# A change to a kernel

A Trainium2 kernel in raw Bass. Each change is traced through the code before it is run; then its result is given, and at the end why.

## The inputs

From the reference program:

~~~python
D_MODEL = 1024
BATCH = 1
SEQ = 512
DEPTH = 2
CONV_GROUPS = 8
CONV_GROUP_DIM = 64
CONV_DIM = CONV_GROUPS * CONV_GROUP_DIM
CONV_WIDTH = 3
GLA_HEADS = 4
GLA_DK = 64
GLA_DV = 128
GLA_RANK = 16
GLA_TAU = 16.0
GLA_CHUNK = 64
SWA_HEADS = 8
SWA_KV_HEADS = 2
SWA_HEAD_DIM = 64
SWA_WINDOW = 128
SWA_BLOCK = 128
ROPE_THETA = 500000.0
ROPE_DIM = SWA_HEAD_DIM // 4
N_BRANCHES = 3
BRANCH_WIDTH = 512
D_FF = 4 * D_MODEL
NORM_EPS = 1e-6
SPLITS = (CONV_DIM, CONV_DIM, CONV_DIM,
          GLA_HEADS * GLA_DK, GLA_HEADS * GLA_DK, GLA_HEADS * GLA_DV, GLA_HEADS * GLA_DV, GLA_RANK,
          SWA_HEADS * SWA_HEAD_DIM, SWA_KV_HEADS * SWA_HEAD_DIM, SWA_KV_HEADS * SWA_HEAD_DIM,
          N_BRANCHES * D_MODEL)
N_IN = sum(SPLITS)
kernel_name = "hybrid_conv_gla_swa_parallel_gated"
_drawn_inputs = setup_inputs
def setup_inputs(seed: int = 0) -> dict:
    key = jax.random.key(seed)
    ks = jax.random.split(key, 20)
    f32 = jnp.float32
    nrm = lambda k, shape, scale: jax.random.normal(k, shape, f32) * scale
    x = jax.random.normal(ks[0], (BATCH, SEQ, D_MODEL), f32)
    positions = jnp.broadcast_to(jnp.arange(SEQ, dtype=jnp.int32)[None, :], (BATCH, SEQ))
    return {
        "x": x,
        "positions": positions,
        "norm1_w": 1.0 + nrm(ks[1], (DEPTH, D_MODEL), 0.02),
        "w_in": nrm(ks[2], (DEPTH, D_MODEL, N_IN), D_MODEL ** -0.5),
        "conv_w": nrm(ks[3], (DEPTH, CONV_WIDTH, CONV_DIM), CONV_WIDTH ** -0.5),
        "conv_b": nrm(ks[4], (DEPTH, CONV_DIM), 0.02),
        "gla_wa2": nrm(ks[5], (DEPTH, GLA_RANK, GLA_HEADS * GLA_DK), GLA_RANK ** -0.5),
        "gla_ba": nrm(ks[6], (DEPTH, GLA_HEADS * GLA_DK), 0.1),
        "gla_onorm_w": 1.0 + nrm(ks[7], (DEPTH, GLA_DV), 0.02),
        "q_norm_w": 1.0 + nrm(ks[8], (DEPTH, SWA_HEAD_DIM), 0.02),
        "k_norm_w": 1.0 + nrm(ks[9], (DEPTH, SWA_HEAD_DIM), 0.02),
        "sinks": nrm(ks[10], (DEPTH, SWA_HEADS), 0.5),
        "w_branch": nrm(ks[11], (DEPTH, N_BRANCHES, BRANCH_WIDTH, D_MODEL), BRANCH_WIDTH ** -0.5),
        "w_o": nrm(ks[12], (DEPTH, D_MODEL, D_MODEL), D_MODEL ** -0.5),
        "norm2_w": 1.0 + nrm(ks[13], (DEPTH, D_MODEL), 0.02),
        "w_up": nrm(ks[14], (DEPTH, D_MODEL, D_FF), D_MODEL ** -0.5),
        "w_down": nrm(ks[15], (DEPTH, D_FF, D_MODEL), D_FF ** -0.5),
    }
def setup_inputs(seed=0):
    import zlib
    import numpy as np
    out = dict(_drawn_inputs(seed))
    spreads = {}
    factors = {'conv_b': 4.375,
     'gla_ba': 2.973,
     'gla_onorm_w': 6.801,
     'q_norm_w': 8.0,
     'k_norm_w': 8.0,
     'sinks': 56.848}
    for name, (base, spread) in spreads.items():
        noise = np.random.default_rng([zlib.crc32(name.encode()), seed]).standard_normal(out[name].shape)
        drawn = base * np.exp(spread * noise) if base else spread * noise
        out[name] = __import__('jax').numpy.asarray(drawn.astype(out[name].dtype))
    for name, factor in factors.items():
        out[name] = (out[name] * factor).astype(out[name].dtype)
    return out
~~~

## The kernel

This version passes the check below. Parts that the changes do not touch are left out, as marked.

~~~python
import concourse.bass as bass
from concourse import mybir
from contextlib import ExitStack
import numpy as np
D_MODEL, SEQ, DEPTH = 1024, 512, 2
P = 128
KT = D_MODEL // P
TT = SEQ // P
CONV_DIM, GLA_HEADS, GLA_DK, GLA_DV, GLA_RANK, GLA_CHUNK = 512, 4, 64, 128, 16, 64
SWA_HEADS, SWA_KV, SWA_DIM = 8, 2, 64
N_BRANCH, BRANCH_W, D_FF = 3, 512, 4096
BK = BRANCH_W // P
CHUNKS = SEQ // GLA_CHUNK
EPS = 1e-6
SIZES = dict(cx=CONV_DIM, cb=CONV_DIM, cc=CONV_DIM, gq=256, gk=256, gv=512, gr=512, ga=GLA_RANK,
             sq=512, sk=128, sv=128, gates=N_BRANCH * D_MODEL)
COL = {}
for _name, _n in SIZES.items():
    COL[_name] = sum(SIZES[x] for x in list(SIZES)[:len(COL)])
SLAB_COLS = 256
KVA_COLS = 256
QUARTERS = 4
SPLIT = 4
AHEAD = 3
TOKEN_KINDS = ("kva", "sq", "gv", "gr", "wa", "wb")
PRODUCTS = 7
PRODUCT = (0, 4, 5, 2, 3, 1, 6)
PLACE = [PRODUCT.index(i) for i in range(PRODUCTS)]
PAIRS = 2
PROJ = ([f"gq{i}" for i in range(2)] + [f"gk{i}" for i in range(2)]
        + [f"{kind}{i}" for kind in ("kva", "sq", "gv", "gr", "cx", "cc", "cb") for i in range(4)])
GATES = [f"{kind}{8 * g + 4 * half + i}" for g in range(N_BRANCH) for half in range(2)
         for kind in ("gate", "br") for i in range(4)]
W_O = [f"{kind}{i}" for kind in ("wa", "wb") for i in range(4)]
MLP = [u for q in range(QUARTERS) for u in [f"up{8 * q + i}" for i in range(8)]
       + [f"dn{14 * q + i}" for i in range(PRODUCTS * PAIRS)]]
LAYER = PROJ + GATES + W_O + MLP
UNIT = {u: i for i, u in enumerate(LAYER)}
UNITS = len(LAYER)
def step_of(word):
    return word.rstrip("0123456789"), int("0" + word[len(word.rstrip("0123456789")):])
def pieces_of(word):
    unit, _, some = word.partition(".")
    whole = range(TT) if step_of(unit)[0] in TOKEN_KINDS else range(2)
    return unit, [int(c) for c in some] if some else list(whole)
PE_ORDER = """gq0.0 gq1.0 UT0 gk0.0 UT1 gk1.0 UT2 UT3 NROW gq0.1 gq1.1 gk0.1 gk1.1 kva0 kva1 kva2 kva3 sq0.012 AT sq0.3 sq1.0 ZA
# ... lines 47 to 50 left out
ACT_ORDER = """+gk1 attz ss0 ss1 UT0 ss2 ss3 UT1 UT2 UT3 +kva0 +kva1 +kva2 +kva3 +sq0 +sq1 +sq2 kva0 kva1 kva2 kva3 +sq3 +gv0 ZA +gv1
# ... lines 52 to 55 left out
DVE_ORDER = """+gk1 UT0 RN UT1 UT2 UT3 +kva0 NROW gk0 +kva1 +kva2 gk1 +kva3 +sq0 +sq1 +sq2 kva0 kva1 kva2 kva3 +sq3 AT +gv0 ZA ZB
# ... lines 57 to 60 left out
PE_LATE = """wa0 wa1 wa2 wa3 wb0.01 V0 V1 V2 V3 wb0.23 wb1 wb2 wb3 up0.0 V4 V5 V6 V7 up1.0 up2.0 up3.0 up0.1 up1.1 up2.1 up3.1 up4
# ... lines 62 to 65 left out
ACT_LATE = """+wa3 +wb0 +wb1 +wb2 +wb3 V0 V1 V2 V3 +up0 +up1 +up2 sq0 sq1 +up3 sq2 V4 V5 V6 V7 sq3 +up4 rl0 hh0 +up5 rl1 +up6 rl2
# ... lines 67 to 74 left out
DVE_LATE = """+wa3 +wb0 +wb1 ra0 +wb2 ra1 ra2 ra3 +wb3 V0 V1 V2 V3 +up0 +up1 ta0 +up2 rb0 rb1 rb2 rb3 +up3 ta1 V4 V5 V6 V7 RM +up4
# ... lines 76 to 86 left out
SLAB = {}
# ... lines 88 to 95 left out
SLABS = len(set(SLAB.values()))
ACC_BANKS = {}
# ... lines 98 to 108 left out
    elif _kind in ("gq", "gk"):
# ... lines 110 to 112 left out
ACC_USE, ACC_USES = {}, [0] * 4
# ... lines 114 to 117 left out
TILE_OF = {}
# ... lines 119 to 121 left out
TILES = sum(len(ACC_BANKS[k]) - 1 for k in TILE_OF)
FILL = {}
def add_fills(layer, words):
    for word in words:
        FILL[layer, word] = len(FILL)
# ... lines 127 to 142 left out
X_DONE = sorted((max(PLACE[i] for i in products), row, half) for row, half, products in
                ((0, 0, (0, 1)), (0, 1, (0, 2, 3, 5)), (1, 1, (0, 2, 4, 3)), (1, 0, (0, 2, 4, 6))))
X_TILES = [(2 * _row + _t, _half) for _place in range(PRODUCTS) for _t in range(2)
           for _p, _row, _half in X_DONE if _p == _place]
X_RIGHT = max(n for n, (_, _half) in enumerate(X_TILES) if _half) + 1
PC = dict(cw=0, cb=12, ba=16, on=18, qn=19, kn=19 + SWA_DIM, sink=19 + 2 * SWA_DIM)
N_PARAMS = 19 + 2 * SWA_DIM + SWA_HEADS
ROPE_HALF = SWA_DIM // 4 // 2
CC = dict(ident=0, invf=128, ones=136, scan=137, swam=649)
N_CONST = 905
HEADS_Q = SWA_HEADS + SWA_KV
PARAM_DMAS = 3
TWO_PI = 6.283185307179586
PI_1, PI_2 = 6.28125, 0.001934051513671875
PI_3 = TWO_PI - PI_1 - PI_2
ROUND = 1.5 * 2.0 ** 23
def hybrid_trunk(nc, x, positions, params, w_in, gla_wa2, w_branch, w_o, w_up, w_down, norms, consts, gmask, out):
    f32, f32r, i32 = mybir.dt.float32, mybir.dt.float32r, mybir.dt.int32
    ALU, ACT, AX = mybir.AluOpType, mybir.ActivationFunctionType, mybir.AxisListType
    ctx = ExitStack()
    with ctx:
        TILE = 2048
        BASE = -(-nc.sbuf_base // 64) * 64
        def at(name, tile, shape, dt=f32, extra=0):
            return nc.alloc_sbuf_tensor_at(name, [P] + shape, dt, offset=BASE + tile * TILE + extra)
        x_tok = at("x_tokens", 0, [TT, D_MODEL])
        uh = at("uh", 8, [KT, SEQ], f32r)
        ul = at("ul", 16, [KT, SEQ], f32r)
        raw = [at(f"raw{i}", 24 + 4 * i, [KT, SLAB_COLS]) for i in range(2)]
# ... lines 172 to 179 left out
        S = at("gla_states", 48, [2, CHUNKS, P])
        gq = at("gla_q", 52, [2, SEQ])
# ... lines 182 to 202 left out
        T = [T3[:, i, :] for i in range(3)]
# ... lines 204 to 221 left out
        def after(name, shape, dt=f32):
            nonlocal o
            t = nc.alloc_sbuf_tensor_at(name, [P] + shape, dt, offset=BASE + o)
            o += -(-4 * int(np.prod(shape)) // 64) * 64
            return t
        cst = after("consts", [N_CONST])
# ... lines 228 to 252 left out
        invf = cst[:, CC["invf"]:CC["invf"] + ROPE_HALF]
        scanm = cst[:, CC["scan"]:CC["scan"] + SEQ]
        swam = cst[:, CC["swam"]:CC["swam"] + 2 * P]
        neg4, d4, sum4, es4, den4 = ([small[:, 8 * i + 4 * j:8 * i + 4 * j + 4] for j in range(2)] for i in range(5))
        m4, one_col, zero_col = small[:, 40:44], small[:, 45:46], small[:, 46:47]
        acc = [ctx.enter_context(nc.psum_tensor(f"acc{i}", [P, SEQ], f32)) for i in range(4)]
        bank = [ctx.enter_context(nc.psum_tensor(f"bank{i}", [P, SEQ], f32)) for i in range(4)]
        def sem(name):
            return ctx.enter_context(nc.semaphore(name))
        in_full, masks_full, pos_full, gm_full, nw_full, par_full, out_full = map(
            sem, "in_full masks_full pos_full gm_full nw_full par_full out_full".split())
        x_full = [sem(f"x_full{i}") for i in range(TT)]
        raw_full = [sem(f"raw_full{i}") for i in range(2)]
        raw_free = [sem(f"raw_free{i}") for i in range(2)]
        down_full = [sem(f"down_full{i}") for i in range(PAIRS)]
        down_free = [sem(f"down_free{i}") for i in range(PAIRS)]
        acc_free = [sem(f"acc_free{i}") for i in range(4)]
        bank_free = [sem(f"bank_free{i}") for i in range(4)]
        (par_free, hi_done, lo_done, unit_done, tile_done, bank_full, ready0, rs_ready, a_ready, ga_ready,
         z_biased, softplus_ready, b_ready, gla_exps, gla_qk, kva_read, sq_sq, sq_summed, v_ready, gr_tanh, rg_ready,
         kendT_ready, att_ready, states_ready, yo_sq, yo_summed, ytok_ready, gla_hi, ygla_ready, q_roped, qT_ready,
         conv_val, conv_hi, yconv_ready, pv_hi, yswa_ready, scores_ready, exps_ready, den_ready,
         probs_ready, pprev_ready, pcur_ready, gate_scaled, gate_ready, mixed_done, mx_hi, mx_ready, x_upd,
         x_summed, u_hi, u_ready, hid_val, hid_hi, hid_ready, sums_val, sums_hi, sums_ready, diff_val, diff_hi,
         diff_ready, b12_summed, b11_summed, b21_summed, b22_summed, folded, g1_ready, angle_ready, sines_ready) = map(sem, """
         par_free hi_done lo_done unit_done tile_done bank_full ready0 rs_ready a_ready ga_ready
         z_biased softplus_ready b_ready gla_exps gla_qk kva_read sq_sq sq_summed v_ready gr_tanh rg_ready
         kendT_ready att_ready states_ready yo_sq yo_summed ytok_ready gla_hi ygla_ready q_roped qT_ready
         conv_val conv_hi yconv_ready pv_hi yswa_ready scores_ready exps_ready den_ready
         probs_ready pprev_ready pcur_ready gate_scaled gate_ready mixed_done mx_hi mx_ready x_upd
         x_summed u_hi u_ready hid_val hid_hi hid_ready sums_val sums_hi sums_ready diff_val diff_hi
         diff_ready b12_summed b11_summed b21_summed b22_summed folded g1_ready angle_ready sines_ready""".split())
        UNIT_CREDIT = SPLIT
        def unit_at(l, u):
            return l * UNITS + UNIT[u]
        def ahead(l, u):
            n = unit_at(l, u) + AHEAD
            return (n // UNITS, LAYER[n % UNITS]) if n < DEPTH * UNITS else None
        def by_rows(u):
            kind, _ = step_of(u)
            return kind in TOKEN_KINDS or kind == "dn"
        def k_tiles(u):
            return BK if step_of(u)[0] == "br" else KT
        def slab_count(l, u):
            return (l * SLABS + SLAB[u]) // 2 + 1
        def slab_ends(u):
            kind, i = step_of(u)
            return i % 4 == 3 if kind == "br" else UNIT[u] % 2 == 1
        def down_block(i, pair):
            product, d = PRODUCT[i % PRODUCTS], down[pair]
            row, col = ((0, 0), (1, 0), (0, 0), (1, 1), (0, 1), (1, 1), (1, 0))[product]
            return d[:, :, row, col * SEQ:(col + 1) * SEQ]
        def raw_view(u):
            kind, i = step_of(u)
            if kind == "dn":
                return down_block(i // 2, i % 2)
            slot = SLAB[u] % 2
            if kind in TOKEN_KINDS:
                return (raw_kv if kind == "kva" else raw4)[slot][:, i % 2 * 2:i % 2 * 2 + 2, :]
            if kind == "br":
                return raw4[slot][:, :, i % 4 * P:i % 4 * P + P]
            return raw[slot][:, :, UNIT[u] % 2 * P:UNIT[u] % 2 * P + P]
        def split_view(high, u):
            if by_rows(u):
                w = (wh_rows if high else wl_rows)[UNIT[u] % SPLIT]
                return w[:, :, 0:KVA_COLS] if u.startswith("kva") else w[:]
            return (wh if high else wl)[UNIT[u] % SPLIT][:, 0:k_tiles(u), :]
        def split_ga(high, u):
            return (wh_rows if high else wl_rows)[UNIT[u] % SPLIT][:, :, KVA_COLS:KVA_COLS + GLA_RANK]
        def raw_ga_view(u):
            return raw_ga[:, UNIT[u] % 4 * 2:UNIT[u] % 4 * 2 + 2, :]
        def done(engine, l, u):
            engine.wait_ge(unit_done, unit_at(l, u) + 1 + UNIT_CREDIT)
            b = ACC_BANKS[u][0]
            return acc[b], acc_free[b]
        def tile_ready(engine, l, key, t):
            banks = ACC_BANKS[key]
            if t < len(banks) - 1:
                engine.wait_ge(tile_done, l * TILES + TILE_OF[key] + t + 1)
            elif len(banks) == TT:
                engine.wait_ge(unit_done, unit_at(l, key + "3") + 1 + UNIT_CREDIT)
            else:
                engine.wait_ge(unit_done, unit_at(l, f"dn{2 * int(key[1:]) + 1}") + 1 + UNIT_CREDIT)
            return acc[banks[t]], acc_free[banks[t]]
        def u_count(l, second, k):
            return (2 * l + second) * KT + (k if second else (k + KT // 2) % KT) + 1
        block = ctx.enter_context(nc.Block())
        @block.sync
        def _(sp):
            sp.dma_start(cst[:, 0:CC["scan"]], consts[:, 0:CC["scan"]]).then_inc(in_full, 16)
            for t in range(TT):
                sp.dma_start(x_tok[:, t, :], x[0, t * P:(t + 1) * P, :]).then_inc(x_full[t], 16)
            sp.dma_start(cst[:, CC["scan"]:], consts[:, CC["scan"]:]).then_inc(masks_full, 16)
            def load(l, u, source, into=None):
                slot = SLAB[u] % 2
                sp.wait_ge(raw_free[slot], slab_count(l, u))
                sp.dma_start(raw[slot][:] if into is None else into, source).then_inc(raw_full[slot], 16)
            def rows(w, l, first, k, col, n):
                return w[l, first:first + k * P, col:col + n].rearrange("(k p) n -> p k n", p=P)
            def project(l, u):
                kind, i = step_of(u)
                slot = SLAB[u] % 2
                if kind == "kva":
                    load(l, u, rows(w_in, l, i * 2 * P, BK, COL["sk"], KVA_COLS), raw_kv[slot][:])
                elif kind in TOKEN_KINDS:
                    load(l, u, rows(w_in, l, i * 2 * P, BK, COL[kind], 2 * SLAB_COLS), raw4[slot][:])
                else:
                    load(l, u, rows(w_in, l, 0, KT, COL[kind] + i * P, SLAB_COLS))
            for l in range(DEPTH):
                project(l, "gq0")
                sp.wait_ge(par_free, l + 1)
                sp.dma_start(raw_ga[:], rows(w_in, l, 0, KT, COL["ga"], GLA_RANK)).then_inc(par_full, 16)
                sp.dma_start(par[:], params[l]).then_inc(par_full, 16)
                sp.dma_start(wa2[:], gla_wa2[l]).then_inc(par_full, 16)
                for u in PROJ[2::2]:
                    project(l, u)
                for g in range(N_BRANCH):
                    for half in range(2):
                        first = 8 * g + 4 * half
                        for i in range(first, first + 4, 2):
                            load(l, f"gate{i}", rows(w_in, l, 0, KT, COL["gates"] + i * P, SLAB_COLS))
                        load(l, f"br{first}", w_branch[l, g, :, half * SEQ:(half + 1) * SEQ].rearrange(
                            "(k p) n -> p k n", p=P), raw4[SLAB[f"br{first}"] % 2][:])
                for u in W_O[::2]:
                    kind, i = step_of(u)
                    load(l, u, rows(w_o, l, i * 2 * P, BK, SEQ * (kind == "wb"), SEQ), raw4[SLAB[u] % 2][:])
                for q in range(QUARTERS):
                    for i in range(8 * q, 8 * q + 8, 2):
                        load(l, f"up{i}", rows(w_up, l, 0, KT, i * P, SLAB_COLS))
                        pair = i % 8 // 2 - 1
                        if pair in range(PAIRS):
                            sp.wait_ge(down_free[pair], l * QUARTERS + q + 1)
                            for k in range(2):
                                block = w_down[l, q * D_MODEL:(q + 1) * D_MODEL, :].rearrange("(h k p) n -> k p h n", h=2, p=P)
                                sp.dma_start(down[pair][:, k], block[2 * pair + k]).then_inc(down_full[pair], 16)
            for n in range(2 * TT):
                t, half = X_TILES[n]
                sp.wait_ge(x_upd, 16 * (DEPTH - 1) + 8 + n + 1)
                cols = slice(half * SEQ, (half + 1) * SEQ)
                sp.dma_start(out[0, t * P:(t + 1) * P, cols], x_tok[:, t, cols]).then_inc(out_full, 16)
            sp.wait_ge(out_full, 16 * 2 * TT)
        @block.tensor
        def _(pe):
            pe.sem_inc(unit_done, UNIT_CREDIT)
            pe.wait_ge(ready0, 1)
            def open_bank(l, name):
                f = FILL[l, name]
                pe.wait_ge(bank_free[f % 4], f // 4 + 1)
                return bank[f % 4]
            def open_acc(l, key, t=0):
                b = ACC_BANKS[key][t]
                pe.wait_ge(acc_free[b], l * ACC_USES[b] + ACC_USE[key, b])
                return acc[b]
            def unit(l, u, right, pieces=(0, 1), ready=None, ready_at=None, gate=None, back=False):
                n, slot, a = k_tiles(u), UNIT[u] % SPLIT, acc[ACC_BANKS[u][0]]
                order = [(k + n // 2) % n if back else k for k in range(n)]
                if 0 in pieces:
                    pe.wait_ge(lo_done, unit_at(l, u) + 1)
                    open_acc(l, u)
                if gate is not None:
                    gate()
                for at_k in range(n // 2 * pieces[0], n // 2 * (pieces[-1] + 1)):
                    k = order[at_k]
                    if ready is not None:
                        pe.wait_ge(ready, ready_at(k))
                    right_h, right_l = right(k)
                    nc.tensor.matmul(a[:], wh[slot][:, k, :], right_h, start=at_k == 0, stop=False)
                    nc.tensor.matmul(a[:], wh[slot][:, k, :], right_l, start=False, stop=False)
                    last = nc.tensor.matmul(a[:], wl[slot][:, k, :], right_h, start=False, stop=at_k == n - 1)
                if 1 in pieces:
                    last.then_inc(unit_done, 1)
            def token_unit(l, u, left_h, left_l, tiles=range(TT), ready=None, ready_at=None):
# ... lines 425 to 427 left out
                if tiles[0] == 0:
                    pe.wait_ge(lo_done, unit_at(l, u) + 1)
                    if ready is not None:
                        pe.wait_ge(ready, ready_at(2 * part + 1))
# ... lines 432 to 445 left out
            def product(l, u, tiles):
# ... lines 447 to 449 left out
                if tiles[0] == 0:
                    pe.wait_ge(lo_done, unit_at(l, u) + 1)
                    ready, first = ((hid_ready, 8 * n), (hid_ready, 8 * n + 4), (sums_ready, 4 * n), (sums_ready, 4 * n),
                                    (diff_ready, 4 * n), (sums_ready, 4 * n), (hid_ready, 8 * n + 4))[i]
# ... lines 454 to 471 left out
            def u_tile(k):
                return uh[:, k, :], ul[:, k, :]
            def transposed_x(l, name, ready, count):
                b = open_bank(l, name)
                pe.wait_ge(ready, count)
                k = step_of(name)[1]
                for t in range(TT):
                    last = nc.tensor.transpose(b[:, t * P:(t + 1) * P], x_tok[:, t, k * P:(k + 1) * P], ident)
                last.then_inc(bank_full, 1)
            def rows(l, name, ready, source):
                b = open_bank(l, name)
                pe.wait_ge(ready, l + 1)
                for t in range(TT):
                    last = nc.tensor.transpose(b[:, t * P:(t + 1) * P], source[:, t:t + 1].broadcast_to([P, P]), ident)
                last.then_inc(bank_full, 1)
            pe.wait_ge(in_full, 16)
            for t in range(TT):
                pe.wait_ge(x_full[t], 16)
            for k in range(KT // 2, KT):
                transposed_x(0, f"UT{k}", in_full, 16)
            for l in range(DEPTH):
                for step in PE_ORDER:
                    word, pieces = pieces_of(step)
                    kind, i = step_of(word)
                    if kind in ("gq", "gk"):
                        unit(l, word, u_tile, pieces, u_ready, lambda k: u_count(l, 0, k), back=True)
                    elif kind in TOKEN_KINDS:
                        token_unit(l, word, uh, ul, pieces)
                    elif word in UNIT:
                        unit(l, word, u_tile, pieces)
                    elif kind == "UT":
                        if l:
                            transposed_x(l, word, x_upd, 16 * l)
                        else:
                            transposed_x(l, word, in_full, 16)
                    elif kind == "NROW":
                        rows(l, word, rs_ready, rst)
                    elif kind == "AT":
                        b = open_bank(l, word)
                        pe.wait_ge(a_ready, l + 1)
                        for t in range(TT):
                            last = nc.tensor.transpose(b[0:GLA_RANK, t * P:(t + 1) * P], a_tok[:, t, :], ident)
                        last.then_inc(bank_full, 1)
                    elif kind == "ZA":
                        for pair in range(2):
                            b = open_bank(l, word + "ab"[pair])
                            pe.wait_ge(ga_ready, l + 1)
                            nc.tensor.matmul(b[:], wa2[:, pair * P:(pair + 1) * P], gaT[0:GLA_RANK, :],
                                             start=True, stop=True).then_inc(bank_full, 1)
                    elif kind in ("KD", "QT"):
                        slot = SWA_HEADS if kind == "KD" else 2 * i
# ... lines 523 to 611 left out
                        def weighted(kv, cur):
                            r = SWA_DIM * kv
                            return nc.tensor.matmul(b[r:r + SWA_DIM, 2 * kv * P:(2 * kv + 2) * P], vd[:, n - 1 + cur, kv, :],
                                                    pT[:, cur, 2 * kv:2 * kv + 2, :].rearrange("p h c -> p (h c)"),
                                                    start=cur == 0 or n == 0, stop=cur == 1)
# ... lines 617 to 630 left out
                            def branches_ready():
                                pe.wait_ge(yconv_ready, l * 4 + 4)
                                pe.wait_ge(ygla_ready, l * 4 + 4)
                                pe.wait_ge(yswa_ready, l * 8 + 8)
                            def y_tile(k):
                                return yh[:, g * BK + k, :], yl[:, g * BK + k, :]
# ... lines 637 to 653 left out
        def _(act):
            act.dma_start(pos_i[:], positions).then_inc(pos_full, 16)
            act.dma_start(nw[:], norms).then_inc(nw_full, 16)
            act.dma_start(gm[:], gmask).then_inc(gm_full, 16)
            def filled(l, name):
                f = FILL[l, name]
                act.wait_ge(bank_full, f + 1)
                return bank[f % 4], bank_free[f % 4]
            def split_high(l, u):
                if u.startswith("dn"):
                    number = step_of(u)[1]
                    n, i, pair = number // 14 + l * QUARTERS, PRODUCT[number % 14 // 2], number % 2
                    if i in (0, 1, 5):
                        act.wait_ge(down_full[pair], (n + 1) * 32)
                    else:
                        act.wait_ge({2: b11_summed, 3: b22_summed, 4: b12_summed, 6: b21_summed}[i], 2 * n + pair + 1)
                else:
                    act.wait_ge(raw_full[SLAB[u] % 2], 16 * slab_count(l, u))
                act.wait_ge(unit_done, unit_at(l, u) + 1)
                if u.startswith("kva"):
                    act.wait_ge(par_full, (l + 1) * 16 * PARAM_DMAS)
                    nc.scalar.activation(split_ga(True, u), raw_ga_view(u), ACT.Copy)
                nc.scalar.activation(split_view(True, u), raw_view(u), ACT.Copy).then_inc(hi_done, 1)
            def split_ahead(l, u):
                if ahead(l, u):
                    split_high(*ahead(l, u))
            def norm_high(l, name, second):
                b, _ = filled(l, name)
                k = step_of(name)[1]
                col = (l + DEPTH * second) * KT + k
                nc.scalar.activation(uh[:, k, :], b[:], ACT.Copy, scale=nw[:, col:col + 1]).then_inc(u_hi, 1)
            def square_sum(t):
                nc.scalar.activation(junk[:], x_tok[:, t, :], ACT.Square,
                                     accum_out=xss[:, t:t + 1]).then_inc(x_summed, 1)
                nc.scalar.drain()
            act.wait_ge(ready0, 1)
            act.wait_ge(angle_ready, 1)
            nc.scalar.activation(sin8[:], angle[:, 0], ACT.Sin)
            nc.scalar.activation(angle[:, 2], angle[:, 0], ACT.Sin, scale=0.5).then_inc(sines_ready, 1)
            act.wait_ge(nw_full, 16)
            for pos in range(AHEAD):
                split_high(0, PROJ[pos])
            for k in range(KT // 2, KT):
                norm_high(0, f"UT{k}", 0)
            for l in range(DEPTH):
                for word in ACT_ORDER:
                    kind, i = step_of(word)
                    nc.scalar.drain()
                    if kind[0] == "+":
                        split_high(l, word[1:])
                    elif kind == "ss":
                        if l:
                            act.wait_ge(x_upd, 16 * (l - 1) + 8 + max(X_TILES.index((i, half)) for half in range(2)) + 1)
                        else:
                            act.wait_ge(x_full[i], 16)
                        square_sum(i)
                    elif kind == "UT":
                        norm_high(l, word, 0)
                    elif kind == "kva":
                        act.wait_ge(rs_ready, l + 1)
                        a, _ = tile_ready(act, l, "kva", i)
                        for kv in range(SWA_KV):
                            part = slice(kv * SWA_DIM, (kv + 1) * SWA_DIM)
                            nc.scalar.activation(sqr[:, 0, i * P:(i + 1) * P][:, part], a[:, part], ACT.Square,
                                                 accum_out=ssq[:, i, SWA_HEADS + kv:SWA_HEADS + kv + 1])
                        nc.scalar.activation(vd[:, i].rearrange("p k d -> p (k d)"), a[:, P:2 * P], ACT.Copy,
                                             scale=rst[:, i:i + 1]).then_inc(kva_read, 1)
                    elif kind == "sq":
# ... lines 722 to 725 left out
                    elif kind == "gv":
                        a, free = tile_ready(act, l, "gv", i)
                        nc.scalar.activation(vt[:, i, :], a[:], ACT.Copy, scale=rst[:, i:i + 1]).then_inc(free, 1)
                        nc.scalar.drain().then_inc(v_ready, 1)
                    elif kind == "gr":
# ... lines 731 to 737 left out
                    elif kind == "cb":
                        act.wait_ge(conv_val, l * 4 + i + 1)
                        nc.scalar.activation(yh[:, i, :], conv[i % 2][:], ACT.Copy).then_inc(conv_hi, 1)
                    elif kind == "mz":
                        nc.scalar.activation(mixed[:, 2 * i:2 * i + 2, :], zero_col.unsqueeze(2).broadcast_to([P, 2, SEQ]),
# ... lines 743 to 759 left out
                    elif kind == "KT":
                        b, free = filled(l, word)
                        nc.scalar.activation(kendT[:, i].rearrange("p t n -> p (t n)"), b[:], ACT.Copy).then_inc(free, 1)
                        nc.scalar.drain().then_inc(kendT_ready, 1)
                    elif kind in ("KD", "QT"):
                        b, free = filled(l, word)
                        nc.scalar.activation(kd[:] if kind == "KD" else sq[:, i, :], b[:], ACT.Copy).then_inc(free, 1)
                        nc.scalar.drain().then_inc(qT_ready, 1)
                    elif kind == "GO":
# ... lines 769 to 776 left out
                    elif kind == "YT":
                        b, _ = filled(l, word)
                        nc.scalar.activation(yh[:, 4 + i, :], b[:], ACT.Copy, scale=par[:, PC["on"]:PC["on"] + 1]).then_inc(gla_hi, 1)
                    elif kind == "SC":
                        act.wait_ge(scores_ready, l * 8 + i + 1)
# ... lines 782 to 794 left out
                    elif kind == "PT":
                        for cur in ((0, 1) if i % TT else (1,)):
                            b, free = filled(l, word + ("cur" if cur else "prev"))
                            nc.scalar.activation(pT[:, cur].rearrange("p h c -> p (h c)"), b[:], ACT.Copy).then_inc(free, 1)
                            nc.scalar.drain().then_inc(pcur_ready if cur else pprev_ready, 1)
                    elif kind == "PV":
# ... lines 801 to 808 left out
                for g in range(N_BRANCH):
                    for half in range(2):
# ... lines 811 to 816 left out
                        for i in range(first, first + 4):
                            split_ahead(l, f"br{i}")
                            if g == N_BRANCH - 1:
                                act.wait_ge(mixed_done, l * 8 + i % 8 + 1)
                                nc.scalar.activation(yh[:, i % 8, :], mixed[:, i % 8, :], ACT.Copy, scale=0.5).then_inc(mx_hi, 1)
                for word in ACT_LATE:
                    kind, i = step_of(word)
# ... lines 824 to 843 left out
                    elif kind == "hh":
                        if k < BK:
                            nc.scalar.activation(h11[0][:, k, :], hid[:, k, 0:2 * P], ACT.Copy).then_inc(hid_hi, 1)
                        else:
                            nc.scalar.activation(h2[0][:, k - BK, :], hid[:, k, :], ACT.Copy).then_inc(hid_hi, 1)
                    elif kind == "dh":
                        act.wait_ge(diff_val, l * QUARTERS + i + 1)
                        nc.scalar.activation(hd[0][:], hd_sum[:], ACT.Copy).then_inc(diff_hi, 1)
                    elif kind == "sh":
                        act.wait_ge(sums_val, l * QUARTERS * BK + i + 1)
                        nc.scalar.activation(hs[0][:, i % BK], hs_sum[:, i % BK], ACT.Copy).then_inc(sums_hi, 1)
                    elif kind == "gc":
                        act.wait_ge(folded, l + 1)
                        key = f"p{PRODUCTS * (QUARTERS - 1) + PLACE[0]}"
                        a, _ = tile_ready(act, l, key, i)
                        nc.scalar.activation(gsum[0][:, i, :], a[:], ACT.Copy).then_inc(g1_ready, 1)
        @block.vector
        def _(dve):
            V = nc.vector
# ... lines 863 to 867 left out
            def filled(l, name):
                f = FILL[l, name]
                dve.wait_ge(bank_full, f + 1)
                return bank[f % 4], bank_free[f % 4]
            def split_low(l, u):
                dve.wait_ge(hi_done, unit_at(l, u) + 1)
                if u.startswith("kva"):
                    V.tensor_tensor(split_ga(False, u), raw_ga_view(u), split_ga(True, u).bitcast(f32), ALU.subtract)
                V.tensor_tensor(split_view(False, u), raw_view(u), split_view(True, u).bitcast(f32),
                                ALU.subtract).then_inc(lo_done, 1)
                if not u.startswith("dn") and slab_ends(u):
                    V.drain().then_inc(raw_free[SLAB[u] % 2], 1)
            def split_ahead(l, u):
                if ahead(l, u):
                    split_low(*ahead(l, u))
            def norm_low(l, name, second):
                k = step_of(name)[1]
                col = (l + DEPTH * second) * KT + k
                b, free = filled(l, name)
                dve.wait_ge(u_hi, u_count(l, second, k))
                V.scalar_tensor_tensor(out=ul[:, k, :], in0=b[:], scalar=nw[:, col:col + 1], in1=uh[:, k, :].bitcast(f32),
                                       op0=ALU.mult, op1=ALU.subtract).then_inc(free, 1)
                V.drain().then_inc(u_ready, 1)
            def scaled_q(l, i):
                a, free = done(dve, l, f"gq{i}")
                V.scalar_tensor_tensor(out=gq[:, i, :], in0=a[:], scalar=GLA_DK ** -0.5, in1=rs[:],
                                       op0=ALU.mult, op1=ALU.mult).then_inc(free, 1)
            def scaled_gate(l, i):
                a, free = done(dve, l, f"gate{i}")
                V.tensor_tensor(gt[:, i % 4, :], a[:], rs[:], ALU.mult).then_inc(free, 1)
                V.drain().then_inc(gate_scaled, 1)
            def conv_low(l, i):
                dve.wait_ge(conv_hi, l * 4 + i + 1)
                V.tensor_tensor(yl[:, i, :], conv[i % 2][:], yh[:, i, :].bitcast(f32), ALU.subtract).then_inc(yconv_ready, 1)
            def inverse_root(mean, y, scratch, bits):
                V.tensor_scalar(bits, mean.bitcast(i32), 1, None, ALU.logical_shift_right)
                V.drain()
                V.tensor_scalar(y.bitcast(i32), bits, -1, 0x5F3759DF, ALU.mult, ALU.add)
                V.drain()
                for _ in range(3):
                    V.tensor_tensor(scratch, mean, y, ALU.mult)
                    V.drain()
                    V.scalar_tensor_tensor(out=scratch, in0=scratch, scalar=-0.5, in1=y, op0=ALU.mult, op1=ALU.mult)
                    V.drain()
                    V.scalar_tensor_tensor(out=y, in0=scratch, scalar=1.5, in1=y, op0=ALU.add, op1=ALU.mult)
                    V.drain()
            def row_norm(n, y):
                dve.wait_ge(x_summed, (n + 1) * TT)
                V.tensor_scalar(stat[:, 0, 0:TT], xss[:], 1.0 / D_MODEL, EPS, ALU.mult, ALU.add)
                V.drain()
                inverse_root(stat[:, 0, 0:TT], y, stat[:, 2, 0:TT], stat_i[:, 0:TT])
# ... lines 919 to 929 left out
            for part in (PI_1, PI_2, PI_3):
                V.scalar_tensor_tensor(out=angle[:, 0], in0=angle[:, 1], scalar=-part, in1=angle[:, 0],
                                       op0=ALU.mult, op1=ALU.add)
                V.drain()
            V.tensor_scalar(angle[:, 0], angle[:, 0], 3.1415925, -3.1415925, ALU.min, ALU.max).then_inc(angle_ready, 1)
            dve.wait_ge(sines_ready, 1)
            V.tensor_tensor(angle[:, 1], angle[:, 2], angle[:, 2], ALU.mult)
            V.tensor_scalar(nsin8[:], sin8[:], -1.0, None, ALU.mult)
            V.drain()
            for half in range(2):
                V.tensor_scalar(cos16[:, :, half * ROPE_HALF:(half + 1) * ROPE_HALF], angle[:, 1], -2.0, 1.0, ALU.mult, ALU.add)
            dve.wait_ge(nw_full, 16)
            for pos in range(AHEAD):
                split_low(0, PROJ[pos])
            for k in range(KT // 2, KT):
                norm_low(0, f"UT{k}", 0)
            dve.wait_ge(masks_full, 16)
            dve.wait_ge(gm_full, 16)
            for l in range(DEPTH):
                for word in DVE_ORDER:
                    kind, i = step_of(word)
                    V.drain()
                    if kind[0] == "+":
                        split_low(l, word[1:])
                    elif kind == "UT":
                        norm_low(l, word, 0)
                    elif kind == "gk":
                        a, free = done(dve, l, word)
                        V.tensor_tensor(gk[:, i, :], a[:], rs[:], ALU.mult).then_inc(free, 1)
                    elif kind == "kva":
                        dve.wait_ge(par_full, (l + 1) * 16 * PARAM_DMAS)
                        a, free = acc[i], acc_free[i]
                        dve.wait_ge(kva_read, l * 4 + i + 1)
                        V.tensor_tensor(qt[:, i, SWA_HEADS:, :], a[:, 0:P].rearrange("p (k d) -> p k d", k=SWA_KV),
                                        par[:, PC["kn"]:PC["kn"] + SWA_DIM].unsqueeze(1)
# ... lines 965 to 1033 left out
                    elif kind == "ZB":
# ... lines 1035 to 1041 left out
                        V.tensor_tensor(b_end[:].rearrange("p h (c n) -> p (h c) n", n=GLA_CHUNK), bc,
                                        bc[:, :, GLA_CHUNK - 1:GLA_CHUNK].broadcast_to([P, 2 * CHUNKS, GLA_CHUNK]),
                                        ALU.subtract).then_inc(b_ready, 1)
                    elif kind == "QS":
                        for t in range(TT):
# ... lines 1047 to 1059 left out
                        def heads(table, n):
                            return table[:].unsqueeze(2).broadcast_to([P, TT, HEADS_Q, n])
# ... lines 1062 to 1112 left out
                    elif kind == "YT":
                        b, free = filled(l, word)
                        dve.wait_ge(gla_hi, l * 4 + i + 1)
                        V.scalar_tensor_tensor(out=yl[:, 4 + i, :], in0=b[:], scalar=par[:, PC["on"]:PC["on"] + 1],
                                               in1=yh[:, 4 + i, :].bitcast(f32), op0=ALU.mult, op1=ALU.subtract).then_inc(free, 1)
                        V.drain().then_inc(ygla_ready, 1)
                    elif kind == "SC":
# ... lines 1120 to 1154 left out
                def mixed_low(d):
                    dve.wait_ge(mx_hi, l * 8 + d + 1)
                    V.scalar_tensor_tensor(out=yl[:, d, :], in0=mixed[:, d, :], scalar=0.5, in1=yh[:, d, :].bitcast(f32),
                                           op0=ALU.mult, op1=ALU.subtract).then_inc(mx_ready, 1)
                for g in range(N_BRANCH):
                    final = g == N_BRANCH - 1
# ... lines 1161 to 1187 left out
                def scaled_into_x(row, t, half, part):
                    x_at = x_tok[:, 2 * row + t, half * SEQ:(half + 1) * SEQ]
                    return V.scalar_tensor_tensor(out=x_at, in0=part, scalar=rsq2[:, 2 * row + t:2 * row + t + 1], in1=x_at,
                                                  op0=ALU.mult, op1=ALU.add)
                def down_sums(q, place, t):
                    i = PRODUCT[place]
                    a, free = tile_ready(dve, l, f"p{PRODUCTS * q + place}", t)
                    if i in (1, 5, 6):
                        row, half = {1: (0, 0), 5: (0, 1), 6: (1, 0)}[i]
                        scaled_into_x(row, t, half, a[:]).then_inc(free, 1)
                        return
                    g = gsum[{0: 0, 2: 1, 3: 2, 4: 3}[i]][:, t, :]
                    if q == 0:
                        V.tensor_copy(g, a[:]).then_inc(free, 1)
                    else:
                        V.tensor_tensor(g, g, a[:], ALU.add).then_inc(free, 1)
                def fold(i):
                    g1, g6, g5, g7 = (g[:] for g in gsum)
                    if i == 1:
                        V.tensor_tensor(g6, g6, g1, ALU.add)
                        V.drain().then_inc(folded, 1)
                    elif i == 3:
                        V.tensor_tensor(g7, g7, g6, ALU.add)
                    else:
                        row, half, part = {0: (0, 0, g1), 2: (0, 1, g6), 4: (1, 1, g7), 5: (1, 0, g7),
                                           6: (0, 1, g5), 7: (1, 1, g5)}[i]
                        for t in range(2):
                            scaled_into_x(row, t, half, part[:, t, :])
                def down_last(place, t):
# ... lines 1217 to 1219 left out
                    if i == 0:
                        dve.wait_ge(g1_ready, 2 * l + t + 1)
                        scaled_into_x(0, t, 0, a[:]).then_inc(free, 1)
                    elif i == 2:
# ... lines 1224 to 1235 left out
                for word in DVE_LATE:
# ... lines 1237 to 1260 left out
                    elif kind == "hl":
                        k = i % 8
                        dve.wait_ge(hid_hi, l * QUARTERS * 8 + i + 1)
                        if k < BK:
                            V.tensor_tensor(h11[1][:, k, :], hid[:, k, 0:2 * P], h11[0][:, k, :].bitcast(f32),
                                            ALU.subtract).then_inc(hid_ready, 1)
                        else:
                            V.tensor_tensor(h2[1][:, k - BK, :], hid[:, k, :], h2[0][:, k - BK, :].bitcast(f32),
                                            ALU.subtract).then_inc(hid_ready, 1)
                    elif kind == "df":
                        dve.wait_ge(hid_val, (l * QUARTERS + i) * 8 + BK)
# ... lines 1272 to 1316 left out
    half = ROPE_HALF
# ... lines 1318 to 1324 left out
def kernel(**inputs):
# ... lines 1326 to 1328 left out
    def cols(w):
        return w.reshape(DEPTH, -1, P).transpose(0, 2, 1)
# ... lines 1331 to 1338 left out
        np.broadcast_to(sinks, (DEPTH, P, SWA_HEADS))], axis=2)
    norms = np.concatenate([a["norm1_w"], a["norm2_w"]]).reshape(2 * DEPTH * KT, P).T
    consts, gmask = constants()
# ... lines 1342 to 1346 left out
    for name, value in feed.items():
        value = np.ascontiguousarray(value)
        arrays[f"in_{name}_dram"] = value
        args.append(nc.dram_tensor(f"in_{name}_dram", value.shape, mybir.dt.from_np(value.dtype), kind="ExternalInput").ap())
    args.append(nc.dram_tensor("out_0_dram", (1, SEQ, D_MODEL), mybir.dt.float32, kind="ExternalOutput").ap())
# ... lines 1352 to 1355 left out
~~~

## The check

Each version is built for the chip and then run in the instruction-level simulator with its race detector on. The run must end, and the outputs must be finite and agree with the reference within bounds. A version can fail by a data race, a semaphore race, a deadlock, NaN or inf, wrong values, a read of memory that it has not written, or a refusal by the build. The simulator fills memory that was never written with NaN and refuses most reads of bytes that still belong to an earlier tile.

## Change 1, to the kernel above

~~~diff
--- before.py
+++ after.py
@@ -22,6 +22,7 @@
 QUARTERS = 4
 SPLIT = 4
 AHEAD = 3
+FIRST = ("gq0", "gq1")
 TOKEN_KINDS = ("kva", "sq", "gv", "gr", "wa", "wb")
 PRODUCTS = 7
 PRODUCT = (0, 4, 5, 2, 3, 1, 6)
@@ -274,14 +275,14 @@
          conv_val, conv_hi, yconv_ready, pv_hi, yswa_ready, scores_ready, exps_ready, den_ready,
          probs_ready, pprev_ready, pcur_ready, gate_scaled, gate_ready, mixed_done, mx_hi, mx_ready, x_upd,
          x_summed, u_hi, u_ready, hid_val, hid_hi, hid_ready, sums_val, sums_hi, sums_ready, diff_val, diff_hi,
-         diff_ready, b12_summed, b11_summed, b21_summed, b22_summed, folded, g1_ready, angle_ready, sines_ready) = map(sem, """
+         diff_ready, b12_summed, b11_summed, b21_summed, b22_summed, folded, g1_ready, angle_ready, sines_ready, first_full, first_hi, first_lo) = map(sem, """
          par_free hi_done lo_done unit_done tile_done bank_full ready0 rs_ready a_ready ga_ready
          z_biased softplus_ready b_ready gla_exps gla_qk kva_read sq_sq sq_summed v_ready gr_tanh rg_ready
          kendT_ready att_ready states_ready yo_sq yo_summed ytok_ready gla_hi ygla_ready q_roped qT_ready
          conv_val conv_hi yconv_ready pv_hi yswa_ready scores_ready exps_ready den_ready
          probs_ready pprev_ready pcur_ready gate_scaled gate_ready mixed_done mx_hi mx_ready x_upd
          x_summed u_hi u_ready hid_val hid_hi hid_ready sums_val sums_hi sums_ready diff_val diff_hi
-         diff_ready b12_summed b11_summed b21_summed b22_summed folded g1_ready angle_ready sines_ready""".split())
+         diff_ready b12_summed b11_summed b21_summed b22_summed folded g1_ready angle_ready sines_ready first_full first_hi first_lo""".split())
         UNIT_CREDIT = SPLIT
         def unit_at(l, u):
             return l * UNITS + UNIT[u]
@@ -340,9 +341,6 @@
         @block.sync
         def _(sp):
             sp.dma_start(cst[:, 0:CC["scan"]], consts[:, 0:CC["scan"]]).then_inc(in_full, 16)
-            for t in range(TT):
-                sp.dma_start(x_tok[:, t, :], x[0, t * P:(t + 1) * P, :]).then_inc(x_full[t], 16)
-            sp.dma_start(cst[:, CC["scan"]:], consts[:, CC["scan"]:]).then_inc(masks_full, 16)
             def load(l, u, source, into=None):
                 slot = SLAB[u] % 2
                 sp.wait_ge(raw_free[slot], slab_count(l, u))
@@ -358,13 +356,26 @@
                     load(l, u, rows(w_in, l, i * 2 * P, BK, COL[kind], 2 * SLAB_COLS), raw4[slot][:])
                 else:
                     load(l, u, rows(w_in, l, 0, KT, COL[kind] + i * P, SLAB_COLS))
+            def x_half(half):
+                cols = slice(half * SEQ, (half + 1) * SEQ)
+                for t in range(TT):
+                    sp.dma_start(x_tok[:, t, cols], x[0, t * P:(t + 1) * P, cols]).then_inc(x_full[t], 16)
+            x_half(1)
+            sp.wait_ge(raw_free[0], 1)
+            sp.dma_start(raw[0][:, KT // 2:, :], rows(w_in, 0, KT // 2 * P, KT // 2, COL["gq"], SLAB_COLS)).then_inc(first_full, 16)
+            x_half(0)
+            sp.dma_start(raw[0][:, 0:KT // 2, :], rows(w_in, 0, 0, KT // 2, COL["gq"], SLAB_COLS)).then_inc(raw_full[0], 16)
             for l in range(DEPTH):
-                project(l, "gq0")
+                if l:
+                    project(l, "gq0")
+                project(l, "gk0")
                 sp.wait_ge(par_free, l + 1)
                 sp.dma_start(raw_ga[:], rows(w_in, l, 0, KT, COL["ga"], GLA_RANK)).then_inc(par_full, 16)
                 sp.dma_start(par[:], params[l]).then_inc(par_full, 16)
                 sp.dma_start(wa2[:], gla_wa2[l]).then_inc(par_full, 16)
-                for u in PROJ[2::2]:
+                if l == 0:
+                    sp.dma_start(cst[:, CC["scan"]:], consts[:, CC["scan"]:]).then_inc(masks_full, 16)
+                for u in PROJ[4::2]:
                     project(l, u)
                 for g in range(N_BRANCH):
                     for half in range(2):
@@ -407,8 +418,13 @@
                 n, slot, a = k_tiles(u), UNIT[u] % SPLIT, acc[ACC_BANKS[u][0]]
                 order = [(k + n // 2) % n if back else k for k in range(n)]
                 if 0 in pieces:
+                    if l == 0 and u in FIRST:
+                        pe.wait_ge(first_lo, FIRST.index(u) + 1)
+                    else:
+                        pe.wait_ge(lo_done, unit_at(l, u) + 1)
+                    open_acc(l, u)
+                elif l == 0 and u in FIRST:
                     pe.wait_ge(lo_done, unit_at(l, u) + 1)
-                    open_acc(l, u)
                 if gate is not None:
                     gate()
                 for at_k in range(n // 2 * pieces[0], n // 2 * (pieces[-1] + 1)):
@@ -503,6 +519,8 @@
                         if l:
                             transposed_x(l, word, x_upd, 16 * l)
                         else:
+                            for t in range(TT):
+                                pe.wait_ge(x_full[t], 32)
                             transposed_x(l, word, in_full, 16)
                     elif kind == "NROW":
                         rows(l, word, rs_ready, rst)
@@ -691,10 +709,15 @@
             nc.scalar.activation(sin8[:], angle[:, 0], ACT.Sin)
             nc.scalar.activation(angle[:, 2], angle[:, 0], ACT.Sin, scale=0.5).then_inc(sines_ready, 1)
             act.wait_ge(nw_full, 16)
-            for pos in range(AHEAD):
-                split_high(0, PROJ[pos])
+            act.wait_ge(first_full, 16)
+            nc.scalar.activation(split_view(True, "gq0")[:, KT // 2:], raw_view("gq0")[:, KT // 2:], ACT.Copy).then_inc(first_hi, 1)
             for k in range(KT // 2, KT):
                 norm_high(0, f"UT{k}", 0)
+            nc.scalar.activation(split_view(True, "gq1")[:, KT // 2:], raw_view("gq1")[:, KT // 2:], ACT.Copy).then_inc(first_hi, 1)
+            act.wait_ge(raw_full[0], 16)
+            for u in FIRST:
+                nc.scalar.activation(split_view(True, u)[:, 0:KT // 2], raw_view(u)[:, 0:KT // 2], ACT.Copy).then_inc(hi_done, 1)
+            split_high(0, "gk0")
             for l in range(DEPTH):
                 for word in ACT_ORDER:
                     kind, i = step_of(word)
@@ -705,7 +728,7 @@
                         if l:
                             act.wait_ge(x_upd, 16 * (l - 1) + 8 + max(X_TILES.index((i, half)) for half in range(2)) + 1)
                         else:
-                            act.wait_ge(x_full[i], 16)
+                            act.wait_ge(x_full[i], 32)
                         square_sum(i)
                     elif kind == "UT":
                         norm_high(l, word, 0)
@@ -939,16 +962,26 @@
             for half in range(2):
                 V.tensor_scalar(cos16[:, :, half * ROPE_HALF:(half + 1) * ROPE_HALF], angle[:, 1], -2.0, 1.0, ALU.mult, ALU.add)
             dve.wait_ge(nw_full, 16)
-            for pos in range(AHEAD):
-                split_low(0, PROJ[pos])
+            def first_low(u, high_done, low_done, k):
+                dve.wait_ge(high_done, FIRST.index(u) + 1)
+                V.tensor_tensor(split_view(False, u)[:, k], raw_view(u)[:, k], split_view(True, u)[:, k].bitcast(f32),
+                                ALU.subtract).then_inc(low_done, 1)
+            first_low("gq0", first_hi, first_lo, slice(KT // 2, KT))
             for k in range(KT // 2, KT):
                 norm_low(0, f"UT{k}", 0)
-            dve.wait_ge(masks_full, 16)
-            dve.wait_ge(gm_full, 16)
+            first_low("gq1", first_hi, first_lo, slice(KT // 2, KT))
+            first_low("gq0", hi_done, lo_done, slice(0, KT // 2))
+            first_low("gq1", hi_done, lo_done, slice(0, KT // 2))
+            V.drain().then_inc(raw_free[0], 1)
+            split_low(0, "gk0")
             for l in range(DEPTH):
                 for word in DVE_ORDER:
                     kind, i = step_of(word)
                     V.drain()
+                    if l == 0 and word == "ZB":
+                        dve.wait_ge(masks_full, 16)
+                    if l == 0 and word == "ATT0":
+                        dve.wait_ge(gm_full, 16)
                     if kind[0] == "+":
                         split_low(l, word[1:])
                     elif kind == "UT":
~~~

### Trace

1. Hunks in order.
 - `FIRST = ("gq0", "gq1")` is a new constant.
 - Semaphores `first_full`, `first_hi` and `first_lo` are added at the end of both name lists.
 - SP: the whole-tile x loads and the mask load leave the head. `x_half(1)`, the upper half of `raw[0]`, `x_half(0)` and the lower half of `raw[0]` come instead.
 - SP layer loop: `gq0` is projected only for l=1, `gk0` is explicit, the masks load after the parameters, and the rest is `PROJ[4::2]`.
 - PE `unit`: layer-0 gq0/gq1 wait on `first_lo` for piece 0 and on `lo_done` for piece 1.
 - PE `UT` in layer 0 waits for `x_full[t]` at 32.
 - ACT: gq0/gq1 are split by halves, then gk0. `ss` waits for 32.
 - DVE: `first_low` halves, a hand-written `raw_free[0]` release, and mask waits moved to words `ZB` and `ATT0`.

2. Names and slots. Each list gains the same three names in the same order, so `map(sem, ...)` unpacks. Roughly a hundred semaphores are declared, and the Trainium skill gives 256 per NeuronCore. `PROJ` starts gq0, gq1, gk0, gk1, kva0. The old `PROJ[2::2]` began at gk0. The explicit gk0 plus `PROJ[4::2]` load the same slabs, so none is lost or doubled.

3. Does the raw ring keep its counts? gq0/gq1 is slab 0, slot 0, with `slab_count` 1. SP waits `raw_free[0] >= 1`, as `load` did. The upper half signals `first_full`, and the lower half takes `raw_full[0]` to 16. The next slot-0 slab waits `raw_free[0] >= 2`, which comes from `V.drain().then_inc(raw_free[0], 1)` after all four low halves. ACT's reads come earlier through `first_hi` and `hi_done`. Its later wait is `16 * 2 = 32`, and the count arrives there. The two halves of the weight have separate semaphores, so neither completion can stand in for the other.

4. Do the split counts match? ACT increments `first_hi` to 1 (gq0) and 2 (gq1), then `hi_done` to 1, 2, and 3 with gk0. DVE waits `first_hi` 1, 2 and `hi_done` 1, 2, 3, and raises `first_lo` to 1, 2 and `lo_done` to 1, 2, 3. The next listed word is `+gk1`, with `unit_at + 1 = 4`. The counts agree.

5. Does PE read only finished k tiles? gq uses `back=True` with n=8, so the order is 4,5,6,7,0,1,2,3. Piece 0 runs at_k 0..3, which is k 4..7. Those high and low bytes precede `first_lo` 1 or 2. Piece 1 runs k 0..3 after `lo_done` 1 or 2. gq0.1 opens no accumulator, as before, and continues the group. gk0 is outside `FIRST` and waits `lo_done >= 3`. Closed by the new `elif` wait.

6. Can startup lock? PE transposes UT4..UT7 into the first fills without any split. ACT needs `first_full`, then these fills, then `raw_full[0]`, then gk0's slab. DVE follows: gq0 upper, UT4..7, gq1 upper, both lower halves, gk0. gq0.0 on PE needs `first_lo` 1 and `u_ready` from k 4..7. None of these depends on a later PE word. ACT's gk0 split needs `unit_done >= 3`, and the credit is 4. SP's gk0 load uses slot 1 and depends on none of the new work. No cycle appears, given the initial grants of the free semaphores, which are in lines left out.

7. Operands. `split_view(True, u)[:, k]` with a slice gives [128, 4, 128], the same shape as the raw operand and the high operand bitcast to f32. All are SBUF, and the halves written and read are disjoint.

8. x loads. `x_half(1)` issues four DMAs, tile t incrementing `x_full[t]` by 16. Then `x_half(0)` issues four more to the same four semaphores. Between them SP executes only `sp.wait_ge(raw_free[0], 1)` and a weight DMA start. The wait is for the initial free grant, not for any x transfer. Both DMAs for a tile can therefore be in flight together, and the final value is 32.

9. Who waits on them? PE's head is unchanged: `pe.wait_ge(x_full[t], 16)`, then `transposed_x(0, f"UT{k}", in_full, 16)` for k 4..7. These read x columns 512..1023, which is half 1. The intent is that 16 means half 1 has landed. Does queue order give that? Each transfer spans 128 partitions and thus 16 engines, each adding 1. The Trainium skill's DMA page says completion is not FIFO per issuing engine and that two in-flight DMAs sharing a semaphore can fill an intermediate count between them. For example, 15 increments from half 1 and one from half 0 meet the wait while one engine's 8 partitions of half 1 are missing. Nothing makes SP wait for 16 before the second start, so the wait at 16 can be met by different increments.

10. Do other shared counters do this? `par_full` takes three DMAs and is waited at 48 per layer. `down_full` takes two and is waited at 32 per quarter, with `down_free` gating the next pair. `out_full` is waited at its total. All are full-group waits. `x_full` at 16 of 32 is a partial wait. The waits at 32 in UT0..3 and in `ss` are complete and sound, but they come after the UT4..7 transposes.

11. Moved masks. `masks_full` is now waited before `ZB`, the scan step, where `b_ready` is made. `gm_full` is waited before `ATT0`. The DMA comes after `par_free >= 1` and in l=0 only. The words between are partly left out, so whether any earlier word reads `swam` or `gm`, and whether `ATT0` occurs in `DVE_ORDER`, is not visible. `invf` and `ident` lie in `cst[:, 0:CC["scan"]]`, still loaded first.

12. Weighing. Slab, split and accumulator counters are consistent and no deadlock is seen. The firm finding is PE's unchanged wait at 16 on `x_full[t]`, now fed by two unordered 16-count DMAs. It sits at PE's first x read, ahead of the mask questions. The forecast is a semaphore race there. The unordered read of half 1 is the same fault seen as data. What remains uncertain is whether the detector orders DMAs of one queue.

Verdict before the run: it fails with a semaphore race (chance of passing: 20 in 100).

### Result

The version failed with a semaphore race.

~~~text
SemaphoreRace: PE (I-466) waits for semaphore $107 x_full0 >= 16, which can be met by SP (I-159) (incremented it to 16) and also by SP (I-165) (incremented it to 32): on hardware the wait may pass after either.
~~~

## Trying a fix

Steps 8 to 10 found this fault. I-159 is the `x_half(1)` load of tile 0 (to 16) and I-165 the `x_half(0)` load (to 32). The other `x_full[t]` share the slip. Each half needs its own semaphore; waiting on SP between the halves would also order them, but would hold back its queue.

~~~diff
--- before.py
+++ after.py
@@ -264,4 +264,5 @@
             sem, "in_full masks_full pos_full gm_full nw_full par_full out_full".split())
         x_full = [sem(f"x_full{i}") for i in range(TT)]
+        x_upper = [sem(f"x_upper{i}") for i in range(TT)]
         raw_full = [sem(f"raw_full{i}") for i in range(2)]
         raw_free = [sem(f"raw_free{i}") for i in range(2)]
@@ -360,5 +361,5 @@
                 cols = slice(half * SEQ, (half + 1) * SEQ)
                 for t in range(TT):
-                    sp.dma_start(x_tok[:, t, cols], x[0, t * P:(t + 1) * P, cols]).then_inc(x_full[t], 16)
+                    sp.dma_start(x_tok[:, t, cols], x[0, t * P:(t + 1) * P, cols]).then_inc((x_upper if half else x_full)[t], 16)
             x_half(1)
             sp.wait_ge(raw_free[0], 1)
@@ -503,5 +504,5 @@
             pe.wait_ge(in_full, 16)
             for t in range(TT):
-                pe.wait_ge(x_full[t], 16)
+                pe.wait_ge(x_upper[t], 16)
             for k in range(KT // 2, KT):
                 transposed_x(0, f"UT{k}", in_full, 16)
@@ -521,5 +522,5 @@
                         else:
                             for t in range(TT):
-                                pe.wait_ge(x_full[t], 32)
+                                pe.wait_ge(x_full[t], 16)
                             transposed_x(l, word, in_full, 16)
                     elif kind == "NROW":
@@ -729,5 +730,6 @@
                             act.wait_ge(x_upd, 16 * (l - 1) + 8 + max(X_TILES.index((i, half)) for half in range(2)) + 1)
                         else:
-                            act.wait_ge(x_full[i], 32)
+                            act.wait_ge(x_upper[i], 16)
+                            act.wait_ge(x_full[i], 16)
                         square_sum(i)
                     elif kind == "UT":
~~~

Every x semaphore now has one DMA and every wait asks for its full 16. PE reads the upper columns after `x_upper`, and UT0 to UT3 add `x_full`; ACT's square sums, which read both halves, wait for both. Four more semaphores keep the declared total near one hundred. The waits form no cycle. The remaining risk is a hidden fault in the moved mask waits, whose readers and word lists are partly left out. Chance of passing: 80 in 100.

The patched version passed the check.

The pass confirms that one semaphore per half clears the reported race in the simulator; the patched version was not run on a chip. The patch cures the fault and adds no order between the two loads of a tile. It costs four semaphores. Separate semaphores are not strictly needed: a wait for 32 at PE's head would also be sound, but would hold UT4 to UT7 until the lower halves have landed. The pass also covers the moved mask waits with this input, though left-out lines hide their readers. Of the other printed DMA counters, `out_full` is waited at its total. `par_full`, `down_full` and `raw_full` are waited at the full count of each group, and SP waits on `par_free`, `down_free` or `raw_free` before it starts the next group. The increments of `par_free` and `down_free` are in lines left out.

## Why change 1 failed

The deciding rule is on the Trainium skill's DMA page: engines finish independently, and two in-flight DMAs that share a semaphore can fill an intermediate count between them. Before the change each `x_full[t]` had one whole-tile DMA, so 16 was its full count. By that page a chip could be harmed too: PE could transpose x columns that have not landed. No chip run is shown.

The trace in hindsight. The forecast was right, and steps 8 and 9 decided it. The semaphore estimate in step 2 recounts to 27 + 71 = 98, and the patched version has 102. The message settles step 12's doubt: the checker does not treat the two DMAs of one queue as enough. The pass of the patched version, with the same mask moves and split halves, settles step 11's doubt and step 6's cycle question for the simulator only. Steps 3 and 6 rest partly on left-out lines for the `SLAB` slots and the initial `raw_free` grant, and step 11 on the left-out `DVE_ORDER` words.

To carry over. When one DMA is split into two on the same semaphore, check every wait on that semaphore for a value below the new total. A partial wait is sound if it asks for the first part's full count and the second part's increments are ordered after that wait, or after the increments of the first part that it counts, as when the second start is held until the first has fully completed. Otherwise give each part its own semaphore, or wait for the full total.
